# A change to a kernel

A Trainium2 kernel in Tile. Each change is traced through the code before it is run; then its result is given, and at the end why.

## The inputs

From the reference program:

~~~python
D_MODEL = 1024
BATCH = 1
SEQ = 512
DEPTH = 2
DEC_BATCH = 8
DEC_SEQ = 8
PAST_LEN = 4096
PAGE_SIZE = 128
N_BRANCH = 4
CHUNK = 64
NORM_EPS = 1e-6
MIN_FORGET = 1e-30
HG_H = 4
HG_DK = 64
HG_DV = 64
HG_W = HG_H * HG_DV
GLA_H = 4
GLA_DK = 32
GLA_DV = 64
GLA_RANK = 16
GLA_TAU = 16.0
GLA_W = GLA_H * GLA_DV
RW_H = 4
RW_N = 64
RW_W = RW_H * RW_N
RW_DECAY_RANK = 64
RW_A_RANK = 64
RW_G_RANK = 128
RW_COLS = 3 * RW_W + RW_DECAY_RANK + RW_A_RANK + RW_G_RANK
RW_LN_EPS = 64e-5
RET_H = 4
RET_DK = 64
RET_DV = 64
RET_W = RET_H * RET_DV
ROPE_BASE = 10000.0
BRANCH_W = HG_W
D_FF = 256 * (-(-(8 * D_MODEL) // (3 * 256)))
IN_WIDTHS = (HG_H * HG_DK, HG_H * HG_DK, HG_W, HG_W,
             GLA_H * GLA_DK, GLA_H * GLA_DK, GLA_W, GLA_RANK, GLA_W,
             RW_COLS,
             RET_H * RET_DK, RET_H * RET_DK, RET_W, RET_W,
             N_BRANCH * D_MODEL)
N_IN = sum(IN_WIDTHS)
RW_WIDTHS = (RW_W, RW_DECAY_RANK, RW_W, RW_W, RW_A_RANK, RW_G_RANK)
~~~

The reference program's inputs, by name, type and shape:

~~~text
x_prompt: float32 [1, 512, 1024]
x_sample: float32 [8, 8, 1024]
state_hgrn: float32 [2, 8, 4, 64, 64]
state_gla: float32 [2, 8, 4, 32, 64]
state_rwkv: float32 [2, 8, 4, 64, 64]
state_rwkv_shift: float32 [2, 8, 1024]
state_ret: float32 [2, 8, 4, 64, 64]
attn_norm_w: float32 [2, 1024]
w_in: float32 [2, 1024, 7952]
hg_lb_logits: float32 [2, 256]
hg_norm_w: float32 [2, 64]
gla_wa2: float32 [2, 16, 128]
gla_ba: float32 [2, 128]
gla_norm_w: float32 [2, 64]
rw_mu: float32 [2, 1024]
rw_w0: float32 [2, 256]
rw_w2: float32 [2, 64, 256]
rw_a0: float32 [2, 256]
rw_a2: float32 [2, 64, 256]
rw_g2: float32 [2, 128, 256]
rw_kk: float32 [2, 256]
rw_ka: float32 [2, 256]
rw_rk: float32 [2, 256]
rw_ln_w: float32 [2, 256]
rw_ln_b: float32 [2, 256]
w_branch: float32 [2, 4, 256, 1024]
w_out: float32 [2, 1024, 1024]
ffn_norm_w: float32 [2, 1024]
w_ffn_in: float32 [2, 1024, 5632]
w_ffn_out: float32 [2, 2816, 1024]
final_norm_w: float32 [1024]
~~~

## The kernel

This version passes the check below. Parts that the changes do not touch are left out, as marked.

~~~python
import math
from contextlib import ExitStack
import numpy as np
import concourse.bass as bass
import concourse.tile as tile
from concourse import mybir
from concourse.masks import make_identity
F32 = mybir.dt.float32
F16 = mybir.dt.float16
I32 = mybir.dt.int32
AF = mybir.ActivationFunctionType
ALU = mybir.AluOpType
PSUM = bass.MemoryType.PSUM
ADD, SUB, MUL, MAX, MIN = ALU.add, ALU.subtract, ALU.mult, ALU.max, ALU.min
D = 1024
SEQ = 512
NS = 64
T = SEQ + NS
HW = T // 2
DEPTH = 2
DFF = 2816
KT = D // 128
WS = 256.0
HS = 64.0
AS = 16.0
PH = 1.0 / (WS * HS)
PA = 1.0 / (WS * AS)
RMS_EPS = 1e-6
LN_EPS = 64e-5
RWC = math.exp(-0.5)
C_RW = 64
C_GL = 128
GLA_TAU = 16.0
GW = 576
RINGS = {"u": 23, "e": 6, "gs": 6, "gt": 8, "gq": 5, "gd": 4, "rd": 2, "rs": 6, "r2": 4, "r1": 3, "rk": 2, "rq": 6, "w": 4}
SIZE = {"u": 2304, "e": 1152, "gs": 2304, "gt": 1152, "gq": 512, "gd": 4608, "rd": 4608, "rs": 2304, "r2": 2304, "w": 2304,
        "r1": 1024, "rk": 1536, "rq": 512}
PS = {"b": 4, "g": 2, "r": 2}
PACE = {"rw": ("rw", "g3", "g3", 140), "hg": ("hg", "g0", "g0", 64), "gl": ("gl", "rt", "g1", 64),
        "rt": ("rt", "g2", "g2", 30)}
COL_HG, COL_GLA, COL_RW, COL_RET, COL_GATE = 0, 1024, 1808, 2832, 3856
PARAMS = [("attn_norm_w", 8), ("ffn_norm_w", 8), ("rw_w0", 2), ("rw_a0", 2), ("rw_kk", 2), ("rw_ka", 2),
          ("rw_rk", 2), ("rw_ln_w", 2), ("rw_ln_b", 2), ("hg_lb_logits", 2), ("gla_ba", 1),
          ("hg_norm_w", 1), ("gla_norm_w", 1)]
PBASE = {}
# ... lines 46 to 49 left out
PFIN = _r
NPAR = _r + 8
CF = {}
CI = {}
def host_constants():
    f = []
    pos = 0
    def put(name, a):
        nonlocal pos
        a = np.asarray(a, np.float32).reshape(128, -1)
        CF[name] = (pos, a.shape[1])
        pos += a.shape[1]
        f.append(a)
# ... lines 63 to 76 left out
    put("rw_mp", np.tile(np.concatenate([tri_s, tri_i], 1), (2, 1)))
    put("rw_ms", np.tile(np.concatenate([tri_s * blk, tri_i * blk], 1), (2, 1)))
# ... lines 79 to 93 left out
    put("scan64", np.tile((t % C_RW != 0).astype(np.float32), (128, 1)))
    put("scan8", np.tile((t[:64] % 8 != 0).astype(np.float32), (128, 1)))
# ... lines 96 to 103 left out
    posv = np.concatenate([np.arange(SEQ), 4096 + np.tile(np.arange(8), 8)]).astype(np.float32)
    ang = (posv[:, None] * inv[None, :]).astype(np.float32).astype(np.float64)
    cos, sin = np.cos(ang).T, np.sin(ang).T
    inchunk = np.concatenate([np.arange(SEQ) % C_GL, np.tile(np.arange(8), 8)])
# ... lines 108 to 119 left out
    for m in (64, 32, 16, 8, 4, 2, 1):
        r = (u // m) * 2 * m + m
        tt = r + u % m
        ok = (c[:, None] // (2 * m) == tt[None, :] // (2 * m)) & (
            (c[:, None] < r[None, :]) | ((c[:, None] == r[None, :]) & (tt == r)[None, :]))
        lev.append(ok.astype(np.int32))
    return np.ascontiguousarray(np.concatenate(f, 1)), np.ascontiguousarray(rot), np.ascontiguousarray(
        np.stack(lev, 1))
LEVELS = (64, 32, 16, 8, 4, 2, 1)
def run(steps):
    for _ in steps:
        pass
def result(steps):
    while True:
        try:
            next(steps)
        except StopIteration as e:
            return e.value
# ... lines 138 to 150 left out
class Net:
    def __init__(self, ctx, tc, t):
        self.tc, self.nc, self.io = tc, tc.nc, t
        nc = self.nc
        def pool(name, bufs, **k):
            return ctx.enter_context(tc.tile_pool(name=name, bufs=bufs, **k))
        self.cp = pool("const", 1)
        self.wp = pool("wraw", 4)
        self.gp = pool("misc", 1)
        self.dr = pool("dram", 2, space=bass.MemoryType.DRAM)
        self.rings = {n: pool("ring_" + n, b) for n, b in RINGS.items()}
        self.pss = {n: pool("ps_" + n, b, space=PSUM) for n, b in PS.items()}
    def t(self, ring, shape, name, dt=F32):
        assert int(np.prod(shape[1:])) * (2 if dt == F16 else 4) <= SIZE[ring], (shape, name)
        return self.rings[ring].tile(list(shape), dt, tag=ring, name=name)
    def psum(self, ring, shape, name):
        return self.pss[ring].tile(list(shape), F32, tag="p" + ring, name=name)
    def cf(self, name):
        o, n = CF[name]
        return self.cst[:, o:o + n]
    def par(self, name, l, i):
        b, n = PBASE[name]
        c = b + l * n + i
        return self.pc[:, c:c + 1]
    def wload(self, pieces, nk, ncols, rings=("w",)):
# ... lines 176 to 178 left out
        for g, k0 in enumerate(range(0, nk, step)):
            kn = min(step, nk - k0)
            n = kn * ncols
            raw = self.wp.tile([128, GW], F32, tag="raw", name="raw")
# ... lines 183 to 192 left out
            nc.scalar.activation(hl[:, 0, :n], raw[:, :n], AF.Copy, scale=WS)
            nc.vector.scalar_tensor_tensor(hl[:, 1, :n], raw[:, :n], WS, hl[:, 0, :n], op0=MUL, op1=SUB)
            tiles.append(hl[:, :, :n].rearrange("p a (k c) -> p a k c", k=kn))
        return lambda k: (tiles[k // step][:, 0, k % step], tiles[k // step][:, 1, k % step])
    def gemm(self, ps, w, ks, c0, m, rhs, step=4):
        nc = self.nc
        for i, k in enumerate(ks):
            if i and i % step == 0:
                yield
            hi, lo = rhs(k)
            wh, wl = (a[:, c0:c0 + m] for a in w(k))
            nc.tensor.matmul(ps, wh, hi, start=i == 0, stop=False)
            nc.tensor.matmul(ps, wh, lo, start=False, stop=False)
            nc.tensor.matmul(ps, wl, hi, start=False, stop=i == len(ks) - 1)
    def split(self, out_hi, out_lo, src, scale=1.0):
        nc = self.nc
        nc.scalar.activation(out_hi, src, AF.Copy, scale=scale)
        if scale == 1.0:
            nc.vector.tensor_tensor(out_lo, src, out_hi, op=SUB)
        else:
            nc.vector.scalar_tensor_tensor(out_lo, src, scale, out_hi, op0=MUL, op1=SUB)
    def setup_x(self):
        nc, t, cp = self.nc, self.io, self.cp
        nc.scalar.preload_act_table_set("natural_log_exp_and_others")
        ncf = t["c_f"].shape[1]
        self.cst = cp.tile([128, ncf], F32, name="cst")
        self.pc = cp.tile([128, NPAR], F32, name="pc")
        self.eps = cp.tile([128, 2], F32, name="eps")
        self.xd = self.dr.tile([KT, 128, T], F32, name="xd")
# ... lines 222 to 229 left out
        def load(c):
            xt.append([self.t(("gs", "rs")[c // 3], [128, 512], "xin") for _ in range(2)])
            for q, a in enumerate(xt[c]):
                cs = slice(512 * q, 512 * q + 512)
                n = 96 if c < 5 else SEQ - 480
                nc.sync.dma_start(out=a[:n], in_=t["x_prompt"][0, 96 * c:96 * c + n, cs])
                if c == 5:
                    nc.sync.dma_start(out=a[n:96], in_=xs[:, cs])
# ... lines 238 to 246 left out
        def then():
            for c in range(3, 6):
                load(c)
            self.first_norm(0)
            for c in range(3, 6):
                self.squares(c)
        self.xss = []
        return self.mix_units(0, then)
    def squares(self, c):
        if c % 3 == 0:
            self.xss.append(self.t("rq", [128, 3, 2], "xss")[:96])
        for q, a in enumerate(self.xt[c]):
            sq = self.t("e", [128, 512], "xsq", F16)[:96]
            self.nc.scalar.activation(sq, a[:96], AF.Square, accum_out=self.xss[c // 3][:, c % 3, q:q + 1])
# ... lines 261 to 285 left out
    def setup(self):
        nc, t, cp = self.nc, self.io, self.cp
        rows = self.wp.tile([128, GW], F32, tag="raw", name="prow")[:, :128]
# ... lines 289 to 296 left out
        self.lev = cp.tile([128, 7, 64], I32, name="lev")
        self.smu = cp.tile([128, KT, 18], F32, name="smu")
# ... lines 299 to 328 left out
        self.nka = cp.tile([128, 4], F32, name="nka")
# ... lines 330 to 332 left out
        sm = cp.tile([128, 8, 2], F32, name="lbs")
        nc.vector.tensor_tensor(sm[:, 0], lg[:, 0], lg[:, 1], op=MAX)
        for l in range(2):
            nc.vector.tensor_tensor(sm[:, 1 + l], lg[:, l], sm[:, 0], op=SUB)
        nc.scalar.activation(sm[:, 1:3], sm[:, 1:3], AF.Exp)
        nc.vector.tensor_tensor(sm[:, 3], sm[:, 1], sm[:, 2], op=ADD)
# ... lines 339 to 341 left out
        self.lb = cp.tile([128, 2, 2, 2], F32, name="lb")
        nc.vector.tensor_tensor(self.lb[:, 0, 0], sm[:, 1], sm[:, 1], op=SUB)
        nc.vector.tensor_tensor(sm[:, 4], sm[:, 1], sm[:, 2], op=ADD)
        nc.vector.tensor_tensor(self.lb[:, 1, 0], sm[:, 4], sm[:, 1], op=SUB)
        nc.vector.tensor_scalar(self.lb[:, :, 1], self.lb[:, :, 0], -1.0, 1.0, op0=MUL, op1=ADD)
        self.qt = [cp.tile([128, 4, 64], F32, name=f"qt{i}") for i in range(3)]
        self.qg = [cp.tile([128, 4, 64], F32, name=f"qg{i}") for i in range(3)]
        self.qm = [cp.tile([128, 4, 128], F32, name=f"qm{i}") for i in range(2)]
        self.sc = [cp.tile([128, 4, 128], F32, name=f"sc{i}") for i in range(2)]
        self.scs = cp.tile([64, 4, 64], F32, name="scs")
        self.vz = [cp.tile([128, 2, 256], F32, name=f"vz{i}") for i in range(2)]
        self.kvb = [cp.tile([128, 2, 128], F32, name=f"kvb{i}") for i in range(2)]
        self.abk = [cp.tile([128, 128], F32, name=f"abk{i}") for i in range(2)]
        self.ab = cp.tile([128, 9, 2, 64], F32, name="rw_ab")
        self.ub = cp.tile([128, 9, 2, 64], F32, name="rw_ub")
        self.bb = [cp.tile([128, 2, 64], F32, name=f"rw_bb{i}") for i in range(2)]
        self.xb = cp.tile([128, 2, 64], F32, name="rw_xb")
        self.qb = [cp.tile([128, 2, 128], F32, name=f"rt_qb{i}") for i in range(2)]
# ... lines 360 to 364 left out
    def chunk_sums(self, out, x, mask):
        for t0 in range(0, T, 128):
            a = self.cf(mask) if t0 < SEQ else self.cf("scan8")
            ts = slice(t0, t0 + a.shape[1])
            self.nc.vector.tensor_tensor_scan(out[:, ts], a, x[:, ts], 0.0, op0=MUL, op1=ADD)
    def sq_acc(self, k, half, last=False):
        nc = self.nc
        hs = slice(half * HW, half * HW + HW)
        sq = self.t("e" if k else "rk", [128, HW], "sq")
        nc.scalar.activation(sq, self.x[k][:, hs], AF.Square)
        self.last = sq
        if k == 0:
            self.acc[half] = sq
        elif not last:
            nc.vector.tensor_tensor(self.acc[half], self.acc[half], sq, op=ADD)
    def rstd(self, half):
        nc = self.nc
        ps = self.psum("g", [128, HW], "rps")
        nc.tensor.matmul(ps, self.cf("ones"), self.acc[half], start=True, stop=True)
        r = self.t("e", [128, HW], "rstd")
        nc.scalar.activation(r, ps, AF.Ln, scale=1.0 / D, bias=self.eps[:, 0:1])
        nc.scalar.activation(r, r, AF.Exp, scale=-0.5)
        return r
    def norm_half(self, name, l, half, keep=False):
        nc = self.nc
        hs = slice(half * HW, half * HW + HW)
        if half == 0:
            self.h = [self.t("u", [128, 2, T], f"h{k}", F16) for k in range(KT)]
        self.norm_tiles(name, l, half, self.rstd(half), [x[:, hs] for x in self.x], keep)
    def norm_tiles(self, name, l, half, r, x, keep):
        nc = self.nc
        hs = slice(half * HW, half * HW + HW)
        for k in range(KT):
            o = x[k] if keep else self.t("e", [128, HW], "nrm")
            hi, lo = self.h[k][:, 0, hs], self.h[k][:, 1, hs]
            nc.vector.scalar_tensor_tensor(o, x[k], self.par(name, l, k), r, op0=MUL, op1=MUL)
            nc.scalar.copy(hi, o)
            (nc.gpsimd if k % 3 == 2 or l == half == 0 and k % 2 else nc.vector).tensor_tensor(lo, o, hi, op=SUB)
    def hl_rhs(self, tiles, half):
        hs = slice(half * HW, half * HW + HW)
        return lambda k: (tiles[k][:, 0, hs], tiles[k][:, 1, hs])
    def proj(self, w, c0, m, evac):
        for half in range(2):
            ps = self.psum("b", [128, HW], "pb")
            yield from self.gemm(ps[:m], w, range(KT), c0, m, self.hl_rhs(self.h, half))
            evac(ps[:m], half)
            yield
    def w_in(self, l, pieces, n):
        return self.wload([(self.io["w_in"][l][:, c:c + w], o, w) for c, o, w in pieces], KT, n, self.rings_in)
    def copy_evac(self, dst, scale):
        nc = self.nc
        def f(ps, half):
            nc.scalar.activation(dst[:, half * HW:half * HW + HW], ps, AF.Copy, scale=scale)
        return f
    def silu_evac(self, dst, scale):
        nc = self.nc
        def f(ps, half):
            hs = slice(half * HW, half * HW + HW)
            th = self.t("e", [128, HW], "th")
            pc = self.t("e", [128, HW], "pcp")
            nc.scalar.activation(th, ps, AF.Tanh, scale=0.5 * PH)
            nc.scalar.activation(pc, ps, AF.Copy, scale=0.5 * PH * scale)
            nc.vector.scalar_tensor_tensor(dst[:, hs], th, 1.0, pc, op0=ADD, op1=MUL)
        return f
    def head_rms_out(self, o, g, wcol, name):
        nc = self.nc
        out = [self.t("u", [128, 2, T], "bo", F16) for _ in range(2)]
        for j in range(2):
# ... lines 433 to 445 left out
            nc.vector.tensor_tensor(o[j], o[j], g[j], op=MUL)
            self.split(out[j][:, 0], out[j][:, 1], o[j])
        self.bo[name] = out
    def load_sst(self, name, l, j):
        src = self.io[name][l].rearrange("b h k v -> h k b v")
        out = []
        for b0 in (0, 4):
            s = self.t("rs", [128, 4, 128], "sstb")
            self.nc.gpsimd.memset(s, 0.0)
            for q in range(2):
                r = slice(64 * q, 64 * q + 64)
                self.nc.sync.dma_start(out=s[r, :, r], in_=src[2 * j + q][:, b0:b0 + 4])
            out.append(s)
        return out
    def load_states(self, name, l, j=None):
        src = self.io[name][l]
        src = src.rearrange("b h k v -> (h k) b v") if j is None else src.rearrange("b (j h) k v -> j (h k) b v", j=2)[j]
        s = self.t("gs", [128, 8, 64], "sst")
        self.nc.sync.dma_start(out=s, in_=src)
        return s
    def store_state64(self, name, l, j, s):
        dst = self.io[name][l].rearrange("b h k v -> h k b v")
        for q in range(2):
            self.nc.sync.dma_start(out=dst[2 * j + q], in_=s[64 * q:64 * q + 64])
    def rw_units(self, l):
# ... lines 471 to 473 left out
        rw["sh"] = sh = self.gp.tile([128, KT, 9], F32, tag="rsh", name="rsh", bufs=1)
        def unit(name, i, k, pieces):
            def f():
# ... lines 477 to 486 left out
                nc.gpsimd.tensor_scalar(dst[:, 0:1], cur[:, 0:1], -1.0, None, op0=MUL)
                nc.gpsimd.tensor_tensor(ds_[:, :, 0], self.smu[:, k, 8 * l:8 * l + 8], cs[:, :, 0], op=SUB)
                nc.gpsimd.tensor_tensor(ds_[:, :, 1:], cs[:, :, :7], cs[:, :, 1:], op=SUB)
                nc.vector.tensor_tensor(dst[:, 1:SEQ], cur[:, 0:SEQ - 1], cur[:, 1:SEQ], op=SUB)
                mu = self.smu[:, k, 16 + l:17 + l]
                nc.vector.scalar_tensor_tensor(dst, dst, mu, cur, op0=MUL, op1=ADD)
# ... lines 493 to 504 left out
    def rw_shift_out(self, l):
        nc, t = self.nc, self.io
        ps = self.psum("r", [128, 128], "shp")
        nc.tensor.transpose(ps[:72, :], self.rw["sh"].rearrange("p k n -> p (k n)"), self.ident)
        so = self.t("rq", [128, 128], "rsho")[:72]
        nc.scalar.copy(so, ps[:72, :])
        for k in range(KT):
            for dst, src, n in RW_TILES[k]:
                nc.sync.dma_start(out=t["prompt_rwkv_shift"][l][:, src:src + n], in_=so[9 * k:9 * k + 1, dst:dst + n])
                nc.sync.dma_start(out=t["sample_rwkv_shift"][l][:, src:src + n],
                                  in_=so[9 * k + 1:9 * k + 9, dst:dst + n])
    def rw_lora(self, l):
        nc, t = self.nc, self.io
        lw = self.gp.tile([128, 3, 256], F32, tag="rlw", name="rlw", bufs=1)
        nc.gpsimd.memset(lw[64:128, 0], 0.0)
        nc.gpsimd.memset(lw[0:64, 1], 0.0)
        nc.sync.dma_start(out=lw[0:64, 0], in_=t["rw_w2"][l])
        nc.sync.dma_start(out=lw[64:128, 1], in_=t["rw_a2"][l])
        nc.sync.dma_start(out=lw[:, 2], in_=t["rw_g2"][l])
        return lw
    def rw_lora_pair(self, l, j, lw, q, name):
        nc = self.nc
        G = self.rw["G"]
        dst = self.t("rs", [128, T], name)
# ... lines 529 to 540 left out
    def rw_gen(self, l):
# ... lines 542 to 545 left out
        for j in range(2):
            while rw["V"][j] is None:
                yield
            O, BN = yield from self.rwkv_pair(l, j, lw)
# ... lines 550 to 562 left out
            GO = self.rw_lora_pair(l, j, lw, 2, "rw_g")
# ... lines 564 to 567 left out
            nc.vector.scalar_tensor_tensor(O, O, AS, GO, op0=MUL, op1=MUL)
            self.split(o[:, 0], o[:, 1], O)
            out[j] = o
        self.rw_shift_out(l)
    def rwkv_pair(self, l, j, lw):
        nc = self.nc
        R, K, V = (self.rw[n][j] for n in "RKV")
        halves = [slice(0, HW), slice(HW, T)]
        def tmp(name):
            return self.t("rs", [128, T], name)
        def c9(a):
            return a.rearrange("p (c s) -> p c s", c=9)
        SG = self.rw_lora_pair(l, j, lw, 0, "rw_sg")
        yield
        A = self.rw_lora_pair(l, j, lw, 1, "rw_a")
# ... lines 583 to 594 left out
        B = tmp("rb")
# ... lines 596 to 598 left out
        bx = rn
        nc.gpsimd.tensor_tensor(bx, B, SG, op=SUB)
        e2 = tmp("re2")
        nc.scalar.activation(e2, B, AF.Exp, scale=-RWC)
# ... lines 603 to 609 left out
        BR = self.t("rd", [128, 9, 2, 64], "rw_br")
# ... lines 611 to 615 left out
        AB = self.ab
# ... lines 617 to 620 left out
        U = self.ub
        AR = tmp("rw_ar")
# ... lines 623 to 641 left out
        BN = tmp("rw_bn")
# ... lines 643 to 651 left out
        W = yield from inverse
        O = tmp("rw_o")
        S = None
        ahead = yield from self.rw_chunk(0, AB, BR, kp, V, O)
        sst = None
        for c in range(9):
# ... lines 658 to 662 left out
            else:
                S = yield from step
# ... lines 665 to 672 left out
    def rw_chunk(self, c, AB, BR, kp, V, O):
# ... lines 674 to 702 left out
        nc.scalar.copy(tk, tok)
        kt, vt = tk[:, 1], tk[:, 2]
        yield
        ps = self.psum("r", [128, 2, 128], "xvp")
        nc.tensor.matmul(ps[:, 0], abk, vt, start=True, stop=True)
        nc.tensor.matmul(ps[:, 1], kt, vt, start=True, stop=True)
        xv = self.t("r1", [128, 2, 128], "rxv")
        nc.scalar.copy(xv, ps)
# ... lines 711 to 714 left out
    def rw_step(self, l, j, c, ahead, W, BR, AR, eb, O, S, sst):
# ... lines 716 to 718 left out
        tk, xv, bb = ahead
        at, kt, vt = (tk[:, q] for q in range(3))
        if c == 0:
            xs = xv[:, 0]
# ... lines 723 to 745 left out
        yield
        S2 = None
        if not samp:
            sd = xv[:, 1]
# ... lines 750 to 754 left out
            nc.tensor.matmul(np_, at, yn, start=True, stop=True)
            S2 = self.t("rq", [128, 128], "rws")
            nc.vector.scalar_tensor_tensor(S2, np_, eb[:, c:c + 1], sd, op0=MUL, op1=ADD)
        op = self.psum("r", [128, 64], "ops")
        if not samp and S is not None:
# ... lines 760 to 762 left out
        if samp:
# ... lines 764 to 770 left out
            np_ = self.psum("r", [128, 8, 64], "nps8")
            nc.tensor.matmul(np_, kt, ve, start=True, stop=False)
            nc.tensor.matmul(np_, at, ye, start=False, stop=True)
            so = self.t("r2", [128, 8, 64], "rw_sos")
# ... lines 775 to 779 left out
            self.store_state64("sample_rwkv", l, j, so)
        return S2
    def rwkv_inverse(self, U):
        nc = self.nc
        ub = U.rearrange("p c h s -> p c (h s)")
        dg = self.cf("diag16").rearrange("p (g t) -> p g t", t=16)
        W = self.t("rd", [128, 9, 128], "rw_w")
# ... lines 787 to 789 left out
        d1 = self.dr.tile([8, 9, 16, 16], F32, tag="d1", name="rw_d1")
        d2 = self.dr.tile([8, 9, 16, 16], F32, tag="d2", name="rw_d2")
# ... lines 792 to 801 left out
        for k in range(15, 0, -1):
            n = 16 - k
            x = pr[:, :k, :n]
            nc.vector.tensor_tensor(x, pp[:, :k, k:k + 1].to_broadcast([72, k, n]),
                                    wp[:, k:k + 1, k:].to_broadcast([72, k, n]), op=MUL)
            nc.vector.tensor_tensor(wp[:, :k, k:], wp[:, :k, k:], x, op=SUB)
            if k % 2 == 0:
                yield
# ... lines 810 to 814 left out
        def part(c0, m):
            mu = self.t("r2", [128, n, 128], "imu")
            nc.vector.tensor_tensor(mu, ub[:, c0:c0 + n], self.cf(f"rw_l{m}")[:, None, :].to_broadcast([128, n, 128]),
                                    op=MUL)
            return mu
# ... lines 820 to 825 left out
        for c0 in (0, 4):
            w0 = W[:, c0:c0 + n]
            w = w0
            for m in (16, 32):
                tt = self.t("r2", [128, n, 128], "itt")
                nc.vector.transpose(tt.rearrange("p c s -> p (c s)"), w.rearrange("p c s -> p (c s)"))
                yield
                ps = self.psum("r", [128, n, 128], "ixp")
                for i in range(n):
                    nc.tensor.matmul(ps[:, i], mu[:, i], tt[:, i], start=True, stop=True)
                xx = self.t("r2", [128, n, 128], "ixx")
                nc.scalar.copy(xx, ps)
# ... lines 838 to 845 left out
                w2 = self.t("r2", [128, n, 128], "iw") if m == 16 else w0
                nc.vector.tensor_tensor(w2, w, ps, op=SUB)
                w = w2
                yield
        return W
    def gla_core(self, l, q, k, v, lg, nt, load, result):
# ... lines 852 to 854 left out
        B = lg
# ... lines 856 to 872 left out
        O = [self.t("gs", [128, T], "gl_o") for _ in range(2)]
        vw = 256 // nt
        S = None
        for c in range(5):
            samp = c == 4
            n = 64 if samp else 128
            ts = slice(128 * c, 128 * c + n)
            if samp:
                sst = load(0)
# ... lines 882 to 887 left out
            if nt == 1:
                qm = self.qm[c % 2][:, :, :n]
                for h in range(4):
                    r = slice(32 * h, 32 * h + 32)
                    nc.gpsimd.tensor_copy(qm[r, h], q[r, 0, ts])
            ops = [self.gla_level(q, qm, k, B, nt, ts, n, m) for li, m in lv[:1]]
            prev = None
            for i, (li, m) in enumerate(lv):
                if i + 1 < len(lv):
                    ops.append(self.gla_level(q, qm, k, B, nt, ts, n, lv[i + 1][1]))
                if prev is not None:
                    self.gla_pred(*prev)
                yield
                kt, qt = ops[i]
                ps = self.psum("g", [128, 4, 64], f"lvp{nt}")
                for j in range(nt):
                    nc.tensor.matmul(ps[:n, hpt * j:hpt * j + hpt, :n // 2], kt[:, j],
                                     qt[:, hpt * j:hpt * j + hpt, :n // 2], start=True, stop=True)
                prev = sc, ps, li, m, n
            QH = self.t("gt", [128, nt, n], "gl_qh")
            KH = self.t("gt", [128, nt, n], "gl_kh")
            eb = self.t("gq", [128, nt, 8], "glb")
            w = 8 if samp else 128
            nc.scalar.activation(QH, B[:, :, ts], AF.Exp)
            bb = B[:, :, ts].rearrange("p j (c s) -> p j c s", s=w)
            nc.gpsimd.tensor_copy(eb[:, :, :n // w], QH[:, :, w - 1:n:w])
            nc.vector.tensor_tensor(KH.rearrange("p j (c s) -> p j c s", s=w),
                                    bb[:, :, :, w - 1:w].to_broadcast([128, nt, n // w, w]), bb, op=SUB)
            nc.scalar.activation(KH, KH, AF.Exp)
            if samp:
                qz = self.padded(nt)
                for h in range(hpt):
                    r = slice(dk * h, dk * h + dk)
                    nc.gpsimd.tensor_tensor(qz[r, h::hpt], QH[r], q[r, :, ts], op=MUL)
            else:
                nc.gpsimd.tensor_tensor(QH, QH, q[:, :, ts], op=MUL)
            nc.vector.tensor_tensor(KH, KH, k[:, :, ts], op=MUL)
            self.gla_pred(*prev)
            yield
            vz, kh, vs = self.tokens(v, [KH[:, j] for j in range(nt)], ts, n)
            yield
            ops = self.psum("g", [128, 2, 128], "gop")
# ... lines 930 to 936 left out
            for j in range(2):
                nc.scalar.copy(O[j][:, ts], ops[:, j, :n])
            if not samp:
                kv = self.psum("g", [128, nt, vw], "gkv")
                S2 = self.t("gt", [128, nt, vw], "gs")
                for j in range(nt):
                    rhs = vz[:, j] if nt == 2 else vz.rearrange("p j a -> p (j a)")
                    rhs = rhs.rearrange("p (g a b) -> p g a b", a=4, b=64)[:, :, 0::3]
                    nc.tensor.matmul(kv[:, j], kh[:, j], rhs, start=True, stop=True)
                bm = self.cf("head") if nt == 2 else self.cf("gla_head")
                nc.vector.tensor_tensor(S2, kv, bm[:, None, :].to_broadcast([128, nt, vw]), op=MUL)
                if S is not None:
                    for j in range(nt):
                        nc.vector.scalar_tensor_tensor(S2[:, j], S[:, j], eb[:, j, 0:1], S2[:, j],
                                                       op0=MUL, op1=ADD)
                S = S2
            yield
        for j in range(nt):
            self.sample_out(O[j:j + hpt // 2], sst, qz[:, hpt * j:hpt * j + hpt])
            so = self.t("gs", [128, 8, 64], "gl_sos")
            nc.gpsimd.tensor_tensor(so, sst, eb[:, j, :, None].to_broadcast([128, 8, 64]), op=MUL)
            yield
            nc.vector.tensor_tensor(so, so, self.sample_kv(kh, vs, range(j, j + hpt // 2)), op=ADD)
            yield
            if nt == 2:
                self.store_state64("sample_hgrn", l, j, so)
                if j == 0:
                    sst = load(1)
        if nt == 1:
            nc.sync.dma_start(out=self.io["sample_gla"][l].rearrange("b h k v -> (h k) b v"), in_=so)
        for j in range(2):
            nc.vector.tensor_tensor(O[j][:, 0:SEQ:128], O[j][:, 0:SEQ:128], dv[:, j, 0:4], op=ADD)
            nc.vector.tensor_tensor(O[j][:, SEQ:T:8], O[j][:, SEQ:T:8], dv[:, j, 4:12], op=ADD)
        result += [O, S]
        yield
    def gla_level(self, q, qm, k, B, nt, ts, n, m):
        nc = self.nc
        hpt = 4 // nt
        dk = 128 // hpt
        nb = n // (2 * m)
        E = self.t("gt", [128, nt, n], f"le{nt}")
        kt = self.t("gt", [128, nt, n], f"lk{nt}")
        bb, ee = (a.rearrange("p j (b w) -> p j b w", w=2 * m) for a in (B[:, :, ts], E))
        nc.vector.tensor_tensor(ee, bb, bb[:, :, :, m:m + 1].to_broadcast([128, nt, nb, 2 * m]), op=SUB)
        for u, sign in ((0, -1.0), (1, 1.0)):
            e = ee[:, :, :, m * u:m * u + m]
            nc.scalar.activation(e, e, AF.Exp, scale=sign)
        (nc.vector if nt == 2 else nc.gpsimd).tensor_tensor(kt, k[:, :, ts], E, op=MUL)
        qt = self.padded(nt)
        if nt == 1:
            qq = qm.rearrange("p h (b u i) -> p h b u i", u=2, i=m)[:, :, :, 1]
            nc.vector.tensor_tensor(qt[:, :, :n // 2].rearrange("p h (b i) -> p h b i", i=m), qq,
                                    ee[:, :, :, m:].to_broadcast([128, 4, nb, m]), op=MUL)
            return kt, qt
        for h in range(hpt):
            r = slice(dk * h, dk * h + dk)
            qq = q[r, :, ts].rearrange("p j (b u i) -> p j b u i", u=2, i=m)[:, :, :, 1]
            qo = qt[r, h::hpt, :n // 2].rearrange("p j (b i) -> p j b i", i=m)
            nc.vector.tensor_tensor(qo, qq, ee[r, :, :, m:], op=MUL)
        return kt, qt
    def padded(self, nt):
        if nt == 2:
            self.nq += 1
            return self.qt[self.nq % 3]
        self.nqg += 1
        return self.qg[self.nqg % 3]
    def gla_pred(self, sc, ps, li, m, n):
        so = sc[:n, :, :n].rearrange("p h (b u i) -> p h b u i", u=2, i=m)[:, :, :, 1]
        mk = self.lev[:n, li, None, :n // 2].to_broadcast([n, 4, n // 2])
        self.nc.vector.copy_predicated(so, mk.rearrange("p h (b i) -> p h b i", i=m),
                                       ps[:n, :, :n // 2].rearrange("p h (b i) -> p h b i", i=m))
    def tokens(self, v, kx, ts, n):
        nc = self.nc
        nt = len(kx)
        vz = self.vz[self.nvz % 2]
        self.nvz += 1
        tps = self.psum("g", [128, 4, 128], "gtp")
        for j in range(2):
            nc.tensor.transpose(tps[:n, j], v[j][:, ts], self.ident)
        for j in range(nt):
            nc.tensor.transpose(tps[:n, 2 + j], kx[j], self.ident)
# ... lines 1018 to 1036 left out
    def sample_out(self, O, sst, qz):
        nc = self.nc
        nh = 2 * len(O)
        sps = self.psum("g", [128, 4, nh, 16], "gsp")
        for p in range(4):
            nc.tensor.matmul(sps[:, p], sst[:, 2 * p:2 * p + 2].rearrange("p b v -> p (b v)"), qz[:, :, 16 * p:16 * p + 16],
                             start=True, stop=True)
        for h in range(nh):
            r = slice(64 * (h % 2), 64 * (h % 2) + 64)
            o = O[h // 2][r, SEQ:].rearrange("p (q b i) -> p q b i", b=2, i=8)
            for b in range(2):
                nc.vector.tensor_tensor(o[:, :, b], o[:, :, b], sps[64 * b:64 * b + 64, :, h, 8 * b:8 * b + 8], op=ADD)
    def sample_kv(self, kh, vs, pairs):
        nc = self.nc
        kv = self.psum("g", [128, 8, 64], "gk8")
        for i, j in enumerate(pairs):
            ve = self.t("gs", [128, 8, 64], "gve")
            nc.vector.tensor_tensor(ve, vs[:, j, None].to_broadcast([128, 8, 64]),
                                    self.cf("bmask")[:, :, None].to_broadcast([128, 8, 64]), op=MUL)
            nc.tensor.matmul(kv, kh[:, j], ve, start=i == 0, stop=i == len(pairs) - 1)
        return kv
    def hg_units(self, l):
# ... lines 1059 to 1061 left out
        def make(name, i, evac, first=None, after=None):
            def f():
                c = b + {"q": 0, "f": 256, "v": 512, "g": 768}[name] + 128 * i
                w = self.w_in(l, [(c, 0, 128)], 128)
                yield
                if first:
                    first()
                yield from self.proj(w, 0, 128, evac(i))
                if after:
                    after(i)
            return f
        def alloc():
            hg["f"], hg["k"], hg["q"] = (self.t("gd", [128, 2, T], "hg_" + n) for n in "fkq")
        def sig(i):
            def f(ps, half):
                nc.scalar.activation(hg["f"][:, i, half * HW:half * HW + HW], ps, AF.Exp, scale=-PH)
            return f
        def forget(i):
            F, K = hg["f"][:, i], hg["k"][:, i]
            nc.scalar.activation(F, F, AF.Copy, bias=1.0)
            nc.vector.reciprocal(F, F)
            nc.scalar.activation(F, F, AF.Identity, scale=self.lb[:, l, 1, i:i + 1], bias=self.lb[:, l, 0, i:i + 1])
            nc.scalar.activation(K, F, AF.Copy, scale=-1.0, bias=1.0)
            L2.append(self.t("u", [128, T], "hg_l2"))
            nc.vector.tensor_scalar(L2[i], F, 1e-30, 2.0 ** -63, op0=MAX, op1=MIN)
            nc.vector.tensor_scalar(F, F, 2.0 ** -63, None, op0=MAX)
        def logs(i):
            forget(i)
            F = [hg["f"][:, j] for j in range(2)]
            for j in range(2):
                nc.scalar.activation(L2[j], L2[j], AF.Ln, scale=2.0 ** 63)
                nc.scalar.activation(F[j], F[j], AF.Ln)
            for j in range(2):
                nc.vector.scalar_tensor_tensor(F[j], L2[j], 0.0, F[j], op0=MIN, op1=ADD)
        L2 = []
        def tile_of(name):
            def f():
                hg.setdefault(name, []).append(self.t("u", [128, T], "hg_" + name))
            return f
        def done(i):
            hg["ready"] = i + 1
# ... lines 1103 to 1107 left out
    def hg_gen(self, l):
        hg = self.hg
        res = []
        yield from self.gla_core(l, hg["q"], hg["k"], hg["v"], hg["f"], 2,
                                 lambda j: self.load_states("state_hgrn", l, j), res)
        O, S = res
        self.store_prompt64("prompt_hgrn", l, S)
        while hg.get("ready", 0) < 2:
            yield
        yield from self.head_rms_out(O, hg["g"], self.par("hg_norm_w", l, 0), "hg")
    def store_prompt64(self, name, l, S):
        for j in range(2):
            sp = self.t("gq", [128, 1, 64], "sop")
            for h in range(2):
                r = slice(64 * h, 64 * h + 64)
                self.nc.gpsimd.tensor_copy(sp[r, 0], S[r, j, r])
            self.store_state64(name, l, j, sp)
    def gl_units(self, l):
# ... lines 1126 to 1128 left out
        def u_a():
# ... lines 1130 to 1137 left out
            LG = gl["lg"] = self.t("u", [128, 1, T], "gl_lg")
# ... lines 1139 to 1146 left out
            nc.scalar.activation(z1, z1, AF.Ln, bias=1.0)
            nc.vector.scalar_tensor_tensor(LG[:, 0], z, 0.0, z1, op0=MIN, op1=SUB)
            nc.vector.tensor_scalar(LG, LG, 1.0 / GLA_TAU, None, op0=MUL)
        def u_x(name, off, scale):
            def f():
                w = self.w_in(l, [(b + off, 0, 128)], 128)
                yield
                gl[name] = self.t("u", [128, 1, T], "gl_" + name)
                yield from self.proj(w, 0, 128, self.copy_evac(gl[name][:, 0], scale))
            return f
        def u_v(i):
            def f():
                w = self.w_in(l, [(b + 256 + 128 * i, 0, 128)], 128)
                yield
                gl.setdefault("v", []).append(self.t("u", [128, T], "gl_v"))
                yield from self.proj(w, 0, 128, self.copy_evac(gl["v"][i], PH))
            return f
        def u_g():
            w = self.w_in(l, [(b + 656, 0, 128)], 128)
            yield
            g = self.t("u", [128, T], "gl_g")
            yield from self.proj(w, 0, 128, self.silu_evac(g, AS))
            gl["g"].append(g)
        return [u_a, u_x("q", 0, PH * 32 ** -0.5), u_x("k", 128, PH), u_v(0), u_v(1), u_g]
    def gl_gen(self, l):
# ... lines 1172 to 1174 left out
        O, S = res
# ... lines 1176 to 1193 left out
                def rotary(ps, half):
                    hs = slice(half * HW, half * HW + HW)
                    sw, cs, sn = (self.t("e", [128, HW], n) for n in ("rt_sw", "rt_cos", "rt_sin"))
                    nc.sync.dma_start(out=cs, in_=t["c_rot"][0, :, 2 * qq + i, hs])
                    nc.sync.dma_start(out=sn, in_=t["c_rot"][1, :, 2 * qq + i, hs])
                    copy(ps, half)
                    for g in range(4):
                        s = 32 * (g ^ 1)
                        nc.sync.dma_start(out=sw[32 * g:32 * g + 32], in_=x[s:s + 32, hs])
                    nc.vector.tensor_tensor(sw, sw, sn, op=MUL)
                    nc.vector.tensor_tensor(x[:, hs], x[:, hs], cs, op=MUL)
                    nc.vector.tensor_tensor(x[:, hs], x[:, hs], sw, op=ADD)
# ... lines 1206 to 1209 left out
    def rt_gen(self, l):
        nc = self.nc
        Q, K, V = (self.rt[n] for n in "qkv")
        O = [self.t("gs", [128, T], "rt_o") for _ in range(2)]
        gam = self.cf("ret_g")
        S = None
        for c in range(5):
            samp = c == 4
            n = 64 if samp else 128
            ts = slice(128 * c, 128 * c + n)
            mk = self.cf("ret_ms" if samp else "ret_mp")
            sc = []
            for j in range(2):
                qb = self.qb[j][:, :, :n]
                for h in range(2):
                    r = slice(64 * h, 64 * h + 64)
                    nc.gpsimd.tensor_copy(qb[r, h], Q[j][r, ts])
                sps = self.psum("g", [128, 2, n], "rsp")
                nc.tensor.matmul(sps[:n], K[j][:, ts], qb, start=True, stop=True)
                s_ = self.t("gt", [128, 2, n], "rsc")
                nc.vector.tensor_tensor(s_[:n], sps[:n], mk[:n, None, :].to_broadcast([n, 2, n]), op=MUL)
                sc.append(s_)
            yield
            vz, kh, vs = self.tokens(V, [K[j][:, ts] for j in range(2)], ts, n)
            yield
            ops = self.psum("g", [128, 2, 128], "rop")
            for j in range(2):
# ... lines 1237 to 1239 left out
                if S is not None and not samp:
                    nc.tensor.matmul(ops[:, j, :n], S[:, j], Q[j][:, ts], start=False, stop=True)
            for j in range(2):
                nc.scalar.copy(O[j][:, ts], ops[:, j, :n])
            if not samp:
                kv = self.psum("g", [128, 2, 128], "rkv")
                S2 = self.t("gt", [128, 2, 128], "rts")
                for j in range(2):
                    rhs = vz[:, j].rearrange("p (a b) -> p a b", b=64)[:, 0::3]
                    nc.tensor.matmul(kv[:, j], kh[:, j], rhs, start=True, stop=True)
                nc.vector.tensor_tensor(S2, kv, self.cf("head")[:, None, :].to_broadcast([128, 2, 128]), op=MUL)
                if S is not None:
                    nc.vector.tensor_tensor(S2, S2, S, op=ADD)
                for j in range(2):
                    nc.vector.tensor_scalar(S2[:, j], S2[:, j], gam[:, j:j + 1], None, op0=MUL)
                S = S2
            yield
# ... lines 1257 to 1286 left out
                def evac(ps, half):
                    th.append(self.t("e", [128, HW], "gth"))
                    nc.scalar.activation(th[half], ps, AF.Tanh, scale=0.5 * PH)
# ... lines 1290 to 1303 left out
    def tokens_gen(self):
# ... lines 1305 to 1308 left out
        for k in range(4):
# ... lines 1310 to 1315 left out
            for i, (dst, a, b) in enumerate(((b11, b12, b11), (b12, b22, b12), (b22, b22, b11), (b21, b21, b22))):
                nc.vector.tensor_tensor(dst, a, b, op=SUB)
                t = T4[2 * (0, 2, 1, 3)[i] + k // 2][:, k % 2]
                self.split(t[:, 0], t[:, 1], dst)
            yield
    def last_gates(self, l):
        nc, t = self.nc, self.io
        pairs = [(q, bi, name, m) for q, bi, name in ((2, 3, "rt"), (3, 2, "rw")) for m in range(0, KT, 2)]
        def load(bi, m):
            c = COL_GATE + 1024 * bi + 128 * m
            a = []
            for i in range(4):
                r = [128, 4, 128]
                a.append(self.t("w", r, "sraw") if i % 2 else self.wp.tile([128, GW], F32, tag="raw", name="raw")[
                    :, :512].rearrange("p (k c) -> p k c", k=4))
                nc.sync.dma_start(out=a[i], in_=t["w_in"][l][512 * (i % 2):512 * (i % 2) + 512, c + 128 * (i // 2):c + 128 * (
                    i // 2) + 128].rearrange("(k p) c -> p k c", p=128))
            return a
        def branch(bi, m):
            out = []
            for k in range(2):
                raw = self.t("gt", [128, 256], "braw")
                nc.sync.dma_start(out=raw, in_=t["w_branch"][l, bi][128 * k:128 * k + 128, 128 * m:128 * m + 256])
                hl = self.t("gt", [128, 2, 256], "bhl", F16)
                nc.scalar.activation(hl[:, 0], raw, AF.Copy, scale=WS)
                nc.vector.scalar_tensor_tensor(hl[:, 1], raw, WS, hl[:, 0], op0=MUL, op1=SUB)
                out.append((hl[:, 0], hl[:, 1]))
            return out
        self.sw = {}
        prep = [self.strassen_weights(i, lambda bi=p[1], m=p[3]: load(bi, m), "gs", A12="u") for i, p in enumerate(pairs)]
        next(prep[0])
        wb = branch(pairs[0][1], 0)
# ... lines 1348 to 1351 left out
        for i, (q, bi, name, m) in enumerate(pairs):
            if i + 1 < len(pairs):
                next(prep[i + 1])
            def steps():
                for s in range(7):
                    if s < 4:
                        next(prep[i])
                    if s > 2 and i + 1 < len(pairs):
                        next(prep[i + 1])
                    yield
# ... lines 1362 to 1364 left out
            for j, half in ((0, 0), (1, 1), (1, 0), (0, 1)):
# ... lines 1366 to 1374 left out
                if q == 3:
                    mh = self.mh[m + j]
                    self.split(mh[:, 0, hs], mh[:, 1, hs], mg[:, hs], 0.5 * PA * AS)
                yield
            wb = nwb
    def add_x(self, m, half, ps, store, last=False):
        hs = slice(half * HW, half * HW + HW)
        x = self.x[m]
        self.nc.vector.scalar_tensor_tensor(x[:, hs], ps, PA, x[:, hs], op0=MUL, op1=ADD)
        self.sq_acc(m, half, last)
        if store:
            self.nc.sync.dma_start(out=self.xd[m][:, hs], in_=x[:, hs])
    def load_x(self, m):
        self.x[m] = self.t("u", [128, T], f"x{m}")
        self.nc.sync.dma_start(out=self.x[m], in_=self.xd[m])
    def out_proj(self, l):
        nc, t = self.nc, self.io
        def weights(m, rings):
            return self.wload([(t["w_out"][l][:, 128 * m:128 * m + 128], 0, 128)], KT, 128, rings)
        def part(m, w, half):
            ps = self.psum("b", [128, HW], "ob")
            run(self.gemm(ps, w, range(KT), 0, 128, self.hl_rhs(self.mh, half)))
            self.add_x(m, half, ps, True)
# ... lines 1398 to 1412 left out
    def ffn_weights(self, l, m, ring):
        return [self.wload([(self.io["w_ffn_in"][l][:, o + 128 * m:o + 128 * m + 128], 0, 128)], KT, 128, (ring,))
                for o in (0, DFF)]
# ... lines 1416 to 1453 left out
        def advance(pos, drain):
            for g in gens:
                gen, n, start, end, due, steps, _ = g
                while g[0] is not None and pos >= start and (
                        g[6] < steps * (pos - start) / (end - start) or drain and pos >= due):
                    g[6] += 1
                    try:
                        next(gen)
                    except StopIteration:
                        g[0] = None
# ... lines 1464 to 1471 left out
                    if 3 <= i and (k == 2 or k == 4 and i == last - 1):
                        next(units[i + 1])
                    advance(i + min(k, 5) / 6, False)
                else:
                    advance(i + (at["end"] - i) * k / (18 * KT), True)
        advance(at["end"], True)
    def strassen_tokens(self):
        nc = self.nc
        out = [self.t("gd", [128, 4, 2, HW], f"st{i}", F16) for i in range(4)]
        h0, h1 = slice(0, HW), slice(HW, T)
        src = []
        for k in range(4):
            b11, b12, b21, b22 = (self.x[k + o][:, h] for o in (0, 4) for h in (h0, h1))
            for i, (dst, a, b) in enumerate(((b11, b12, b11), (b12, b22, b12), (b22, b22, b11), (b21, b21, b22))):
                nc.gpsimd.tensor_tensor(dst, a, b, op=SUB)
                src.append(((0, 2, 1, 3)[i], k, dst))
        yield out
        for i in (3, 1, 0, 2):
            for j, k, dst in src:
                if i == j:
                    self.split(out[i][:, k, 0], out[i][:, k, 1], dst)
            yield out
    def strassen_weights(self, key, load, ring, **rings):
        nc = self.nc
        a11, a12, a21, a22 = load()
        w = self.sw[key] = {}
        def split(name, a):
            hl = w[name] = self.t(rings.get(name, ring), [128, 2, 4, 128], "h" + name, F16)
            nc.scalar.activation(hl[:, 0], a, AF.Copy, scale=WS)
            nc.vector.scalar_tensor_tensor(hl[:, 1], a, WS, hl[:, 0], op0=MUL, op1=SUB)
        def add(dst, a, b, op):
            nc.gpsimd.tensor_tensor(dst, a, b, op=op)
        yield
        nc.gpsimd.dma_start(out=a21, in_=a22, accum_op=ADD)
        yield
        for name, a, op0, op1 in (("A11", a11, a21, a11), ("A22", a22, a22, a11), ("A12", a12, a12, a11)):
            split(name, a)
            add(a, op0, op1, SUB)
            yield
        for name, a in (("S2", a11), ("S1", a21), ("S3", a22), ("S4", a12)):
            split(name, a)
            yield
    def strassen(self, w, t, prep, ps3, ring, then=None):
        nc = self.nc
        h0, h1 = slice(0, HW), slice(HW, T)
        def product(ring, a, rhs):
            ps = self.psum(ring, [128, HW], "fs" + a)
            for k in range(4):
                hi, lo = rhs(k)
                nc.tensor.matmul(ps, w[a][:, 0, k], hi, start=k == 0, stop=False)
                nc.tensor.matmul(ps, w[a][:, 0, k], lo, start=False, stop=False)
                nc.tensor.matmul(ps, w[a][:, 1, k], hi, start=False, stop=k == 3)
                if k % 2:
                    yield
            next(prep, None)
            return ps
        def b(o, hs):
            return lambda k: (self.h[k + o][:, 0, hs], self.h[k + o][:, 1, hs])
        def tt(i):
            return lambda k: t(i, k)
        def plus(a, p, name):
            o = self.t(ring if name[1] == "c" else "gt", [128, HW], name)
            nc.vector.tensor_tensor(o, a, p, op=ADD)
            if then and name[1] == "c":
                then(o)
            return o
        p1 = self.t("gt", [128, HW], "sp1")
        nc.scalar.copy(p1, (yield from product("b", "A11", b(0, h0))))
        c11 = plus(p1, (yield from product("b", "A12", b(4, h0))), "sc11")
        p4 = yield from product("g", "A22", tt(3))
        u2 = plus(p1, (yield from product("b", "S2", tt(1))), "su2")
        p5 = yield from product("g", "S1", tt(0))
        u4 = plus(u2, p5, "su4")
        u3 = plus(u2, (yield from product(ps3, "S3", tt(2))), "su3")
        c22 = plus(u3, p5, "sc22")
        c21 = plus(u3, p4, "sc21")
        c12 = plus(u4, (yield from product(ps3, "S4", b(4, h1))), "sc12")
        return c11, c12, c21, c22
    def ffn(self, l):
        nc, t = self.nc, self.io
        nm = DFF // 128
        act = [None] * nm
        rings = ["rs"] * 6 + ["gs", "r2"] * 4 + ["gs"] * 2 + ["u"] * 6
        def gated(m, half, g, u):
            hs = slice(half * HW, half * HW + HW)
            if act[m] is None:
                act[m] = self.t(rings[m], [128, 2, T], f"fa{m}", F16)
            sg = self.t("e", [128, HW], "fsg")
            nc.scalar.activation(sg, g, AF.Silu, scale=PH)
            y = self.t("e", [128, HW], "fy")
            nc.vector.scalar_tensor_tensor(y, u, PH * AS, sg, op0=MUL, op1=MUL)
            self.split(act[m][:, 0, hs], act[m][:, 1, hs], y)
        def up(m, w, half):
            ps = [self.psum("b", [128, HW], "fb") for _ in range(2)]
            for p, w_ in zip(ps, w):
                run(self.gemm(p, w_, range(KT), 0, 128, self.hl_rhs(self.h, half)))
            gated(m, half, *ps)
        def load(m):
            q = []
            for o in (0, DFF):
                src = t["w_ffn_in"][l][:, o + 128 * m:o + 128 * m + 128]
# ... lines 1573 to 1577 left out
                for i in range(2):
                    if o and i:
                        a = self.t("w", [128, 4, 128], "sraw")
                    else:
                        a = self.wp.tile([128, GW], F32, tag="raw", name="raw")[:, :512].rearrange("p (k c) -> p k c", k=4)
# ... lines 1583 to 1607 left out
            def steps():
                for q in range(7):
                    if q < 4:
                        next(now)
                    if q > 2 and then:
                        next(then)
                    yield
# ... lines 1615 to 1618 left out
        def weights(m, rings=("w",)):
            return self.wload([(t["w_ffn_out"][l][:, 128 * m:128 * m + 128], 0, 128)], nm, 128, rings)
        def down(m, w, half, then=None):
            ps = self.psum("b", [128, HW], "xb")
            for i, _ in enumerate(self.gemm(ps, w, range(nm), 0, 128, self.hl_rhs(act, half))):
                if i == 3 and then:
                    then()
            self.add_x(m, half, ps, l + 1 < DEPTH, l + 1 == DEPTH and m == KT - 1)
# ... lines 1627 to 1655 left out
        def turn(k):
            x = self.x[k][:, half * HW:half * HW + HW]
            nc.scalar.activation(x, x, AF.Copy, scale=self.pc[:, PFIN + k:PFIN + k + 1])
            for c in range(3):
                if k % 4 == 0:
                    ps[c, k // 4] = self.psum("bgr"[c], [128, 4, 128], "yps")[:96]
                nc.tensor.transpose(ps[c, k // 4][:, k % 4], x[:, 96 * c:96 * c + 96], self.ident)
# ... lines 1663 to 1686 left out
    def run(self):
        units = self.setup_x()
        for l in range(DEPTH):
            self.mix(l, units)
            self.out_proj(l)
            units = self.ffn(l)
RW_TILES = [[(0, 0, 128)], [(0, 128, 128)], [(0, 256, 64), (64, 832, 64)], [(0, 320, 128)], [(0, 448, 128)],
            [(0, 576, 128)], [(0, 704, 128)], [(0, 896, 128)]]
INS = ["x_prompt", "x_sample", "state_hgrn", "state_gla", "state_rwkv", "state_rwkv_shift", "state_ret",
# ... lines 1696 to 1698 left out
OUTS = [("y_prompt", (1, 512, 1024)), ("y_sample", (8, 8, 1024)),
# ... lines 1700 to 1703 left out
def build(tc, **t):
    with ExitStack() as ctx:
        Net(ctx, tc, t).run()
def kernel(**inputs):
# ... lines 1708 to 1713 left out
    aps = {n: nc.dram_tensor("in_" + n, a.shape, mybir.dt.from_np(a.dtype), kind="ExternalInput").ap()
           for n, a in arrays.items()}
    for n, s in OUTS:
        aps[n] = nc.dram_tensor("out_" + n, s, F32, kind="ExternalOutput").ap()
# ... lines 1718 to 1722 left out
~~~

## The check

Each version is built for the chip and then run in the instruction-level simulator with its race detector on. The run must end, and the outputs must be finite and agree with the reference within bounds. A version can fail by a data race, a semaphore race, a deadlock, NaN or inf, wrong values, a read of memory that it has not written, or a refusal by the build. The simulator fills memory that was never written with NaN and refuses most reads of bytes that still belong to an earlier tile. Tile gives a tile its slot at its first write; tiles of one tag take their slots in the order in which the code first writes them, while other ready work may be reordered; a deadlock over slots is found when the kernel is built. The race detector takes semaphore waits and drains, with what follows from them, as order. Queue order serves between TensorE's matmuls and transposes, except in the row-tile case below; on another engine it does not order a compute instruction's write after an earlier compute instruction's read, whatever the distance. It also counts as data races, when nothing orders them, two engines on one PSUM bank and 32-partition quadrant, reads included; two matmuls from different row tiles of one tiling mode into one bank and quadrant; and two Pool instructions in which different Q7 cores both read or both write the same 16 partitions, the cores being counted from each operand's start partition. A wait on an engine's compute instruction covers its earlier compute instructions. Most reads of SBUF or PSUM bytes last written under another tensor's name are refused, padding included.

## Change 1, to the kernel above

~~~diff
--- before.py
+++ after.py
@@ -981,7 +981,8 @@
         for u, sign in ((0, -1.0), (1, 1.0)):
             e = ee[:, :, :, m * u:m * u + m]
             nc.scalar.activation(e, e, AF.Exp, scale=sign)
-        (nc.vector if nt == 2 else nc.gpsimd).tensor_tensor(kt, k[:, :, ts], E, op=MUL)
+        kk, ko = (a.rearrange("p j (b u i) -> p j b u i", u=2, i=m)[:, :, :, 0] for a in (k[:, :, ts], kt))
+        (nc.vector if nt == 2 else nc.gpsimd).tensor_tensor(ko, kk, ee[:, :, :, :m], op=MUL)
         qt = self.padded(nt)
         if nt == 1:
             qq = qm.rearrange("p h (b u i) -> p h b u i", u=2, i=m)[:, :, :, 1]
~~~

### Trace

1. The diff has one hunk, in `gla_level`.
   - It adds views `kk` and `ko` of `k[:, :, ts]` and `kt`, each split as (b u i) with u=2, i=m, keeping index `0` of u.
   - The multiply now writes `ko` from `kk` and `ee[:, :, :, :m]`. Before, it wrote all of `kt` from `k[:, :, ts]` and all of `E`.
   - The buffers touched are `kt`, `E` (tag "gt", 8 slots) and `k`. No PSUM bank, pool size or explicit semaphore changes.

2. Shapes and legality. With nt=2, n=128, m=64, nb is 128/128 = 1, so `ko`, `kk` and `ee[:, :, :, :m]` are all [128, 2, 1, 64]. At m=16, nb=4 and all three are [128, 2, 4, 16]. At m=1 they are [128, 2, 64, 1], with a step of two elements. With nt=1 the j axis is 1. A sample chunk (n=64) at m=4 gives nb=8 and [128, nt, 8, 4]. Dim 0 stays the partition axis and later dims stay inside the row. All operands are F32 in SBUF, so Vector and Pool may both take them. Nothing is refused over shape or memory.

3. Does `E` still hold what the multiply reads? `nc.vector.tensor_tensor(ee, bb, ...)` writes all of `E`. The two `nc.scalar.activation(e, e, AF.Exp, scale=sign)` calls cover u=0 and u=1. The lower half read by the new multiply comes from the u=0 call, and Tile tracks that dependency. `qt` reads `ee[:, :, :, m:]`, the upper half, also written. This read closes.

4. Which bytes of `kt` are written now? The tile is fresh at each call: `kt = self.t("gt", [128, nt, n], f"lk{nt}")`. After the change its only writer is the multiply into `ko`.
   - m=64: columns 0..63 of 128 are written; 64..127 are not.
   - m=16: columns 0..15, 32..47, 64..79 and 96..111 are written; the other 64 are not.
   - m=1: only even columns are written.
   - Sample chunk, m=4, n=64: 0..3, 8..11 and so on up to 56..59 are written; the other 32 are not.
   
   Half of each row stays unwritten on every trip, for nt=1 and nt=2 alike.

5. Is the unwritten half read? The consumer in `gla_core` unpacks `kt, qt = ops[i]` and issues `nc.tensor.matmul(ps[:n, hpt * j:hpt * j + hpt, :n // 2], kt[:, j], ...)`. The operand `kt[:, j]` is [128, n] with every column, and its output takes `ps[:n]`, so the stationary load covers columns 64..127 at m=64. The answer is yes, already for the first level of the first chunk. No memset of `kt` lies between: `gla_level` returns `kt, qt` directly, and the printed loop reads it unchanged.

6. What do those columns hold? "gt" has 8 slots, and each level takes two, E and kt. Seven levels of a 128-token chunk take 14 tiles, then `QH`, `KH` and `S2` follow. Slots are therefore reused within one chunk, and unwritten columns of a later `kt` hold bytes of an earlier E, kt or other "gt" tile, whose read is refused. In a slot not used before, the columns are the never-written fill, NaN. Some lines of `gla_core` before the loop are left out, so which slot the first `kt` gets is not fixed here. Both cases are a read of bytes this tile never wrote.

7. Could the mask make the unused rows harmless? Stationary columns become output partitions, so column c affects only row c of `ps`, and `gla_pred` copies where `self.lev` is set. The mask in `host_constants` includes `(c[:, None] == r[None, :]) & (tt == r)[None, :]`, with r = (u // m) * 2 * m + m. At m=64, r=64, a column in the u=1 half, is selected for tt=64. At m=1 every odd c is selected on the diagonal. Before the change, E at column r was exp(B[r]-B[r]) = 1, so `kt` held k there. Those rows are thus really needed, not merely read: the idea that the lower half suffices fails on the diagonal. Masking also comes after the matmul read, so it could not prevent that read anyway.

8. Order and slots elsewhere. The writer remains one Vector (nt=2) or Pool (nt=1) instruction per level, with a tracked wait to the matmul. On Pool, both inputs and the output span partitions 0..127, so each core stays on its own 16, as the Trainium skill describes in GPSIMD Engine Reference. The partial write still gives `kt` its slot at the same place in code order, so slot order is unchanged. No race or deadlock appears.

9. Weighing. The certain fault is the read of all n columns of `kt[:, j]` with only the u=0 blocks written, on every schedule and at the first level matmul. A never-written slot would also spread NaN through row r into `sc`, but that follows from the same uninitialised read, which is met first. The forecast is a read of memory that the tile has not written.

Verdict before the run: it reads memory that it has not written, or goes out of bounds (chance of passing: 2 in 100).

### Result

The version read memory that it had not written, or went out of bounds.

~~~text
RuntimeError: Attempt to read data for sbuf tensor lk2_986 (id: 157) accessed memory that's partially uninitialized
~~~

## Trying a fix

Steps 4 and 5 found it: `lk2_986`, id 157, is a `kt` named `f"lk{nt}"` at nt=2, its u=1 blocks unwritten. A repair must write them; step 7's diagonal requires `k` there. A mask or shorter matmul would not supply it; copying `k` keeps the multiply halved.

~~~diff
--- before.py
+++ after.py
@@ -982,6 +982,8 @@
             e = ee[:, :, :, m * u:m * u + m]
             nc.scalar.activation(e, e, AF.Exp, scale=sign)
-        kk, ko = (a.rearrange("p j (b u i) -> p j b u i", u=2, i=m)[:, :, :, 0] for a in (k[:, :, ts], kt))
-        (nc.vector if nt == 2 else nc.gpsimd).tensor_tensor(ko, kk, ee[:, :, :, :m], op=MUL)
+        kk, ko = (a.rearrange("p j (b u i) -> p j b u i", u=2, i=m) for a in (k[:, :, ts], kt))
+        eng = nc.vector if nt == 2 else nc.gpsimd
+        eng.tensor_tensor(ko[:, :, :, 0], kk[:, :, :, 0], ee[:, :, :, :m], op=MUL)
+        eng.tensor_copy(ko[:, :, :, 1], kk[:, :, :, 1])
         qt = self.padded(nt)
         if nt == 1:
~~~

The u=0 and u=1 blocks together cover all n columns of `kt` at every level. At c=r the copy gives `k`, as exp(0)=1 did; the other u=1 rows are finite and unselected by `self.lev`. The new risk is one more instruction per level and a changed schedule. Both writers share an engine and partitions 0..127, tile counts and slots stay, and Tile tracks both writes, so a race or deadlock is unlikely. Chance of passing: 91 in 100.

The patched version passed the check.

The run confirms that the copied `u=1` blocks close the read and that the outputs agree with the reference; the patched version was not run on a chip. The patch cures the fault: `kt` is written in full, with `k` at each r. It gives up part of the change, since as many columns of `kt` are written as before it, now by two instructions, though the multiply stays halved.

## Why change 1 failed

The deciding rule comes from the message and the check: a plain matmul's read of an operand that includes unwritten bytes is refused, whatever a later mask does with the result. Before the change `tensor_tensor(kt, k[:, :, ts], E, op=MUL)` wrote every column.

A chip would be harmed too, by the code (not run): `gla_pred` copies the diagonal entry of row r into the scores, and it would be computed from stale SBUF.

The trace in hindsight. Step 5 decided it, on the unwritten half that step 4 counts. Step 7 rightly adds that the diagonal needs those columns, which is why the patched version fills them with `k`. The sample-chunk m=4 case in steps 2 and 4, and the seven levels per chunk in step 6, rest on the left-out lines that form `lv`; the finding does not need them. Step 6 left open whether the unwritten columns hold an earlier tile's bytes or the never-written fill. The message reports a partly uninitialised tile and names no earlier tile. The passing run showed no second fault.

To carry over. When a producer's write is narrowed to part of a fresh tile, check the full extent every consumer reads, and check whether a later mask still selects results from the dropped part, such as a diagonal.
